# A change to a kernel

A Trainium2 kernel in raw Bass. Each change is traced through the code before it is run; then its result is given, and at the end why.

## The inputs

From the reference program:

~~~python
D_MODEL = 1024
BATCH = 1
SEQ = 512
DEPTH = 2
CHUNK = 64
HEAD_DIM = 64
ATT_HEADS = 6
ATT_WIDTH = ATT_HEADS * HEAD_DIM
ATT_LEFT_CHUNKS = 8
ATT_BAND = (ATT_LEFT_CHUNKS + 1) * CHUNK
REL_CLIP = 128
CONV_WIDTH = D_MODEL // 4
CONV_KERNEL = 31
RET_HEADS = 6
RET_WIDTH = RET_HEADS * HEAD_DIM
D_MIX = ATT_WIDTH + CONV_WIDTH + RET_WIDTH
D_IN = 3 * ATT_WIDTH + 2 * CONV_WIDTH + 4 * RET_WIDTH
SPLITS = (ATT_WIDTH, 2 * ATT_WIDTH, 3 * ATT_WIDTH,
          3 * ATT_WIDTH + 2 * CONV_WIDTH,
          3 * ATT_WIDTH + 2 * CONV_WIDTH + RET_WIDTH,
          3 * ATT_WIDTH + 2 * CONV_WIDTH + 2 * RET_WIDTH,
          3 * ATT_WIDTH + 2 * CONV_WIDTH + 3 * RET_WIDTH)
D_FF = 4 * D_MODEL
ROPE_BASE = 10000.0
EPS = 1e-6
NEG_INF = -1e30
DEPTH_2 = 1
ATTN_PATTERNS = ((128, 1), (512, 4), (2048, 16))
N_PATTERNS = 3
HEADS_PER_PATTERN = 4
N_ATTN_HEADS = N_PATTERNS * HEADS_PER_PATTERN
ATTN_WIDTH = N_ATTN_HEADS * HEAD_DIM
Q_BLOCK = 128
REL_BUCKETS = 32
def setup_inputs(seed=0):
    out = dict(first_inputs(seed))
    for name, value in second_inputs(seed + 1).items():
        if name != "x":
            out[name + "_2"] = value
    return out
def setup_inputs(seed=0):
    import zlib
    import numpy as np
    out = dict(_drawn_inputs(seed))
    spreads = {}
    factors = {'norm_mlp_pre': 3.026,
     'norm_mlp_post': 3.213,
     'conv_ln_g': 3.414,
     'conv_ln_b': 3.704,
     'ffn1_norm_2': 8.0,
     'mix_norm_2': 8.0,
     'ssm_a_re_2': 64.0,
     'ssm_a_im_2': 58.008,
     'ssm_log_dt_2': 64.0,
     'ssm_b_re_2': 64.0,
     'ssm_b_im_2': 64.0,
     'ssm_c_re_2': 64.0,
     'ssm_c_im_2': 64.0,
     'rel_table_2': 2.776,
     'mem_norm_2': 8.0,
     'ffn2_norm_2': 24.754,
     'final_norm_2': 8.006}
    for name, (base, spread) in spreads.items():
        noise = np.random.default_rng([zlib.crc32(name.encode()), seed]).standard_normal(out[name].shape)
        drawn = base * np.exp(spread * noise) if base else spread * noise
        out[name] = __import__('jax').numpy.asarray(drawn.astype(out[name].dtype))
    for name, factor in factors.items():
        out[name] = (out[name] * factor).astype(out[name].dtype)
    return out
~~~

## The kernel

This version passes the check below. Parts that the changes do not touch are left out, as marked.

~~~python
from contextlib import ExitStack
import concourse.bass as bass
import numpy as np
from concourse import mybir
F32 = mybir.dt.float32
F32R = mybir.dt.float32r
I32 = mybir.dt.int32
ALU = mybir.AluOpType
ACT = mybir.ActivationFunctionType
AX_X = mybir.AxisListType.X
P = 128
SEQ = 512
TOKT = SEQ // P
DM = 1024
KD = DM // P
DEPTH = 2
HD = 64
# ... lines 18 to 57 left out
    def __init__(self, rows, cols, w, kt, kind, src="", group=None):
        self.rows, self.cols, self.w, self.kt, self.kind, self.src = rows, cols, w, kt, kind, src
        self.group = group
def number(pieces, tok_tiles=None):
    units = 0
# ... lines 63 to 65 left out
        b.tiles = b.w // P if b.kind == "feat" else (tok_tiles[n] if tok_tiles else TOKT)
# ... lines 67 to 74 left out
        b.last = b.group is None or n + 1 == len(pieces) or pieces[n + 1].group != b.group
        b.g = len(groups) - 1
    for b in pieces:
        b.t0 = sum(groups[:b.g])
# ... lines 79 to 81 left out
class Turn:
    def __init__(self, i=0, dn=0, du=0, dt=0):
        self.i, self.dn, self.du, self.dt = i, dn, du, dt
    def n(self, v):
        return v + self.i * self.dn
    def loads(self, n):
        return (n // 2 + 1) * 16 + self.i * (self.dn * 8)
    def u(self, v):
        return v + self.i * self.du
    def t(self, v):
        return v + self.i * self.dt
ONCE = Turn()
# ... lines 94 to 111 left out
    for half in range(2):
# ... lines 113 to 168 left out
def build(nc, ins, outs):
    A = ins
    plan1 = layer_pieces()
    plan2, AT2 = third_pieces()
    with ExitStack() as ctx:
        def at(name, shape, dt, kb):
            return nc.alloc_sbuf_tensor_at(name, shape, dt, offset=BASE + int(kb * 1024))
# ... lines 176 to 181 left out
        x_sb = at("x_sb", [P, KD, SEQ], F32, 48)
        h_hi = at("h_hi", [P, KD, SEQ], F32R, 64)
        h_lo = at("h_lo", [P, KD, SEQ], F32R, 80)
        FZ = 96
        OZ = FZ + 88
        out_sb = at("out_sb", [P, KD, SEQ], F32, OZ)
        CZ = OZ + 16
        ident = at("ident_sb", [P, P], F32, CZ)
        ones = at("ones_sb", [P, P], F32, CZ + 0.5)
        head_ones = at("head_ones_sb", [P, P], F32, CZ + 1)
        swap = at("swap_sb", [P, P], F32, CZ + 1.5)
# ... lines 193 to 204 stand in the diff
        rv = at("rv", [P, TOKT, RET_W], F32, FZ + 18)
        rg = at("rg", [P, 3, SEQ], F32, FZ + 24)
        rqk = at("rqk", [P, 6, SEQ], F32, FZ + 30)
        ca = at("ca", [P, 2, SEQ + PAD], F32, FZ + 42)
# ... lines 209 to 226 left out
        f_hi = at("f_hi", [P, 16, SEQ], F32R, FZ)
        f_lo = at("f_lo", [P, 16, SEQ], F32R, FZ + 32)
        sq_f = at("sq_f", [P, KD, SEQ], F32, FZ + 64)
        tt = at("tt", [P, 4, SEQ], F32, FZ + 80)
        part = at("part", [P, KD, SEQ], F32, 64)
        bank = [ctx.enter_context(nc.psum_tensor(f"gemm{i}", [P, SEQ], F32)) for i in range(4)]
        s_ps = [ctx.enter_context(nc.psum_tensor(f"score{i}", [P, SEQ], F32)) for i in range(2)]
        t_ps = ctx.enter_context(nc.psum_tensor("turned", [P, SEQ], F32))
        o_ps = ctx.enter_context(nc.psum_tensor("mixed", [P, SEQ], F32))
# ... lines 236 to 240 left out
            return flat.rearrange("h (p n) -> p h n", n=width - 1)[:, :, 0:cols]
        consts_in, x_in, table_in, rows_out = sem("consts_in"), sem("x_in"), sem("table_in"), sem("rows_out")
        eps_set, picked, picked_out, eps_made = sem("eps_set"), sem("picked"), sem("picked_out"), sem("eps_made")
        t5_rep = nc.dram_tensor("t5_rep", [PATTERNS, SLOTS, P, ROW], F32, kind="Internal").ap()
# ... lines 245 to 251 stand in the diff
                 "ret_ps", "ret_sc_s", "ret_mix", "ret_out", "y_hi", "f_sq", "f_hi_s", "f_ready", "part_done", "act_own"]
        S = {n: sem(n) for n in names}
        w_in_s = [S["w_in0"], S["w_in1"]]
        def view(buf, b):
            return buf[:, b.slot, 0:b.kt * b.w].rearrange("p (k c) -> p k c", k=b.kt)
        def load_block(sp, src, b, t=ONCE):
            if b.n >= 2:
                sp.wait_ge(S["w_rounded"], t.n(b.n - 1))
                sp.wait_ge(S["w_rest"], t.n(b.n - 1))
            size = b.kt * b.w
            sp.dma_start(w_raw[:, b.slot, 0:size], src[t.n(b.n), :, 0:size]).then_inc(w_in_s[b.slot], 16)
        def round_block(act, plan, n, t=ONCE, whole=False):
# ... lines 264 to 267 left out
            if n >= 2:
                act.wait_ge(S["units"], t.u(plan[n - 2].u1))
            size = WSIZE if whole else b.kt * b.w
            act.activation(w_hi[:, b.slot, 0:size], w_raw[:, b.slot, 0:size], ACT.Copy).then_inc(S["w_rounded"], 1)
        def rest_block(dve, plan, n, t=ONCE, whole=False):
# ... lines 273 to 275 left out
            dve.wait_ge(S["w_rounded"], t.n(n + 1))
            size = WSIZE if whole else b.kt * b.w
            dve.tensor_tensor(w_lo[:, b.slot, 0:size], w_raw[:, b.slot, 0:size],
                              w_hi[:, b.slot, 0:size].bitcast(F32), ALU.subtract).then_inc(S["w_rest"], 1)
        def product(pe, b, hi, lo, t=ONCE, ready=None, k0=None, width=SEQ, tokens=None, between=None):
            tokens = tokens or (lambda m: lambda a: a[:, m * P:(m + 1) * P])
            pe.wait_ge(S["w_rest"], t.n(b.n + 1))
            k0 = b.k0 if k0 is None else k0
            wh, wl = view(w_hi, b), view(w_lo, b)
            for m in range(b.tiles):
                if b.first and b.free:
                    pe.wait_ge(S["g_free"], t.t(b.free))
                for k in range(b.kt):
                    if ready is not None and m == 0:
                        pe.wait_ge(S["h_ready"], ready + k + 1)
                    if b.kind == "feat":
                        c = slice(m * P, (m + 1) * P)
                        dst = bank[b.bank + m][:, 0:width]
                        trio = ((wh[:, k, c], hi[:, k0 + k, :]), (wh[:, k, c], lo[:, k0 + k, :]),
                                (wl[:, k, c], hi[:, k0 + k, :]))
                    else:
                        pick = tokens(m)
                        dst = bank[b.bank + m // 2][:, (m % 2) * 256:(m % 2) * 256 + b.w]
                        h, r = pick(hi[:, k, :]), pick(lo[:, k, :])
                        trio = ((h, wh[:, k, :]), (h, wl[:, k, :]), (r, wh[:, k, :]))
                    for j, (lhs, rhs) in enumerate(trio):
                        mm = pe.matmul(dst, lhs, rhs, start=b.first and k == 0 and j == 0,
                                       stop=b.last and k == b.kt - 1 and j == 2)
                mm.then_inc(S["units"], 1)
                if between:
                    between(m)
# ... lines 307 to 310 left out
        def head_start(engine):
# ... lines 312 to 314 left out
            else:
                engine.sem_inc(S["w_rounded" if engine is nc.scalar else "w_rest"], 2)
        def load_next(sp, q, src, n=0):
            if n:
                sp.wait_ge(S["w_rounded"], n - 1 + q)
                sp.wait_ge(S["w_rest"], n - 1 + q)
            sp.dma_start(w_raw[:, q, :], src).then_inc(w_in_s[q], 16)
        def round_next(act, q, plan=()):
            act.wait_ge(w_in_s[q], (len(plan) // 2 + 1) * 16)
            if plan:
                act.wait_ge(S["units"], plan[len(plan) - 2 + q].u1)
            act.activation(w_hi[:, q, :], w_raw[:, q, :], ACT.Copy).then_inc(S["w_rounded"], 1)
        def rest_next(dve, q, n=0):
# ... lines 328 to 343 stand in the diff
            mm.then_inc(S["norm_turned"], 1)
            pe.wait_ge(S["norm_inv"], i)
            for q in range(n // P):
                mm = pe.matmul(t_ps[:, P * q:P * q + P], inverse[:, q:q + 1].broadcast_to([P, P]), ident[:],
                               start=True, stop=True)
            mm.then_inc(S["norm_spread"], 1)
        def norm_rooted(act, i, n=SEQ):
            act.wait_ge(S["norm_sum"], i)
            act.activation(rs[0:1, 0:n], o_ps[0:1, 0:n], ACT.Sqrt, scale=1.0 / DM,
                           bias=eps_c[0:1, 0:1]).then_inc(S["norm_root"], 1)
        def norm_inverse(dve, i, n=SEQ):
            dve.wait_ge(S["norm_turned"], i)
            dve.reciprocal(inverse[:, 0:n // P], o_ps[:, 0:n // P]).then_inc(S["norm_inv"], 1)
            dve.wait_ge(S["norm_spread"], i)
        def norm_scale(dve, i, k, src, dst, gain, n=SEQ):
            dve.scalar_tensor_tensor(out=dst[:, k, :], in0=src[:, k, :], scalar=gain[:, k:k + 1], in1=t_ps[:, 0:n],
                                     op0=ALU.mult, op1=ALU.mult).then_inc(S["normed"], 1)
        def split_hi(act, i, j, src, wait_sem, wait_base, hi=h_hi):
            for k in range(KD):
                act.wait_ge(wait_sem, wait_base + k + 1)
                act.activation(hi[:, k, :], src[:, k, :], ACT.Copy).then_inc(S["norm_hi"], 1)
        def pre_norm_dve(dve, i, j, gain, n=SEQ, src=x_sb, tmp=out_sb, hi=h_hi, lo=h_lo):
            if i:
                norm_inverse(dve, i, n)
            for k in range(KD + 1):
                if k < KD:
                    norm_scale(dve, i, k, src, tmp, gain, n)
                if k:
                    dve.wait_ge(S["norm_hi"], KD * j + k)
                    dve.tensor_tensor(lo[:, k - 1, :], tmp[:, k - 1, :], hi[:, k - 1, :].bitcast(F32),
                                      ALU.subtract).then_inc(S["h_ready"], 1)
        def post_norm_dve(dve, i, gain, base):
            norm_inverse(dve, i)
            for k in range(KD + 1):
                if k < KD:
                    norm_scale(dve, i, k, out_sb, out_sb, gain)
                if k:
                    dve.wait_ge(S["normed"], KD * i + k)
                    dve.tensor_tensor(x_sb[:, k - 1, :], x_sb[:, k - 1, :], out_sb[:, k - 1, :],
                                      ALU.add).then_inc(S["x_done"], 1)
        gains = {n: par[:, 8 * i:8 * i + 8] for i, n in enumerate(("mix_pre", "mix_post", "mlp_pre", "mlp_post"))}
# ... lines 385 to 387 left out
        W_OUT = 14
        UP = [18, 34]
        DOWN = [26, 42]
        PAIRS = RET_HEADS // 2
        LN = [(ones, (3, 4), CONV_W)] + [(head_ones, (5 + p,), HD) for p in range(PAIRS)]
# ... lines 393 to 399 left out
        with nc.Block() as block:
# ... lines 401 to 408 left out
            def _(pe):
# ... lines 410 to 414 left out
                norm_total(pe, 1, out_sb)
            @block.sync
            def _(sp):
                sp.dma_start(one_hot[:], A["c_one_hot"]).then_inc(table_in, 16)
                sp.wait_ge(eps_set, 1)
                sp.dma_start(table[0:BUCKETS, :], A["rel_table"]).then_inc(table_in, 16)
                sp.dma_start(x_sb[:], A["x"].rearrange("(k p) t -> p k t", p=P)).then_inc(x_in, 16)
                for dst, src in ((ident, "c_ident"), (ones, "c_ones"), (head_ones, "c_head_ones"), (swap, "c_swap")):
# ... lines 423 to 428 stand in the diff
                norm_squares(act, 1, x_sb, out_sb)
                act.wait_ge(eps_made, 1)
                norm_rooted(act, 1)
                for q in range(2):
                    round_next(act, q)
            @block.vector
            def _(dve):
                dve.memset(eps_c[:], EPS).then_inc(eps_made, 1)
                dve.memset(quarter[:], np.pi / 2)
# ... lines 438 to 444 left out
        with nc.Fori(0, DEPTH) as layer:
            with nc.Block() as block:
                @block.sync
                def _(sp):
                    sp.dma_start(par[:, 0:100], A["par1"][layer]).then_inc(S["par_in"], 16)
                    src = layer_weights[layer]
                    head_start(sp)
                    sp.dma_start(bias_rep, A["att_bias_rows"][layer].unsqueeze(1).broadcast_to(
                        [ATT_HEADS, P, BIAS_ROW])).then_inc(S["bias_rep_s"], 16)
                    sp.wait_ge(S["bias_rep_s"], 16)
                    for dst, s in ((cos_t[:], A["c_cos"]), (sin_t[:], A["c_sin"]),
                                   (decay_t[:], A["c_decay"]), (bias_t[:], skewed(bias_rep, BIAS_ROW, SEQ))):
                        sp.dma_start(dst, s).then_inc(S["tab_in"], 16)
                    for b in plan1[2:N_IN]:
                        load_block(sp, src, b)
                    with sp.Fori(0, (len(plan1) - N_IN) // 2) as i:
                        for b in plan1[N_IN:N_IN + 2]:
# ... lines 462 to 467 stand in the diff
                        mat, tiles, _ = LN[j]
                        for q, m in enumerate(tiles):
                            mm = pe.matmul(t_ps[:], mat[:], out_sb[:, m, :], start=q == 0, stop=q == len(tiles) - 1)
                        mm.then_inc(S["ln_mean"], 1)
                    def layer_norm_var(j):
                        mat, tiles, _ = LN[j]
                        pe.wait_ge(S["ln_sq_s"], sum(len(LN[q][1]) for q in range(j + 1)))
                        for q, m in enumerate(tiles):
                            mm = pe.matmul(t_ps[:], mat[:], sq_tile(m), start=q == 0, stop=q == len(tiles) - 1)
                        mm.then_inc(S["ln_var"], 1)
# ... lines 478 to 481 left out
                    for b in plan1[:N_IN]:
                        product(pe, b, h_hi, h_lo, ready=0 if b.n == 0 else None)
                        if b.n == ROTARY_AT:
                            pe.wait_ge(S["g_free"], plan1[9].t0 + 2)
# ... lines 486 to 502 left out
                    def turn(s):
# ... lines 504 to 507 left out
                        for j in range(q + 1):
                            mm = pe.transpose(turn_bank[s % 2][:, P * j:P * j + P], probs[:, s % 4, P * j:P * j + P],
                                              ident[:])
                        mm.then_inc(S["turned_ps"], 1)
                    def mix(s):
# ... lines 513 to 517 left out
                        for j in range(q + 1):
                            mm = pe.matmul(o_ps[r, P * q:P * q + P], av[:, j, HD * h:HD * h + HD],
                                           probs_t[:, s % 2, P * j:P * j + P], start=j == 0, stop=j == q)
                        mm.then_inc(S["mixed_ps"], 1)
                    n = len(steps)
                    pe.wait_ge(S["g_free"], plan1[N_IN].t0)
# ... lines 524 to 562 left out
                            layer_norm_var(p)
                    pe.wait_ge(S["ret_out"], PAIRS)
                    pe.wait_ge(S["ln_root"], PAIRS)
                    layer_norm_mean(PAIRS)
# ... lines 567 to 573 stand in the diff
                        for b in plan1[first.n:first.n + 2]:
                            product(pe, b, h_hi, h_lo, ready=2 * KD if b.n == UP[0] else None)
                        with pe.Fori(0, 3) as i:
# ... lines 577 to 586 stand in the diff
                    head_start(act)
                    split_hi(act, 0, 0, out_sb, S["normed"], 0)
                    def evacuate(b, dst, func=ACT.Copy):
                        for m in range(b.tiles):
                            act.wait_ge(S["units"], b.u0 + (m + 1 if b.kind == "feat" else m // 2 * 2 + 2))
                            act.activation(dst(m), tile_of(b, m), func).then_inc(S["g_free"], 1)
                    act.wait_ge(rows_out, 16 * PATTERNS)
                    def layer_norm_sq(j):
                        _, tiles, width = LN[j]
                        before = sum(len(LN[q][1]) for q in range(j))
                        for q, m in enumerate(tiles):
                            act.wait_ge(S["centred"], before + q + 1)
                            act.activation(sq_tile(m), out_sb[:, m, :], ACT.Square).then_inc(S["ln_sq_s"], 1)
# ... lines 600 to 623 left out
                    for q in range(2):
                        act.wait_ge(S["ln_done"], q + 1)
                        act.activation(out_sb[:, 3 + q, :], out_sb[:, 3 + q, :], ACT.Silu).then_inc(S["act_own"], 1)
                    steps = [(h, q) for h in range(ATT_HEADS) for q in range(TOKT)]
                    n = len(steps)
                    for s in range(n + 3):
# ... lines 630 to 643 left out
                        if s >= 3 and (s - 2) % (2 * TOKT) == 0:
                            pair = (s - 2) // (2 * TOKT)
                            act.wait_ge(S["mixed_ps"], 2 * TOKT * pair)
                            act.activation(out_sb[:, pair - 1, :], o_ps[:], ACT.Copy).then_inc(S["att_out"], 1)
                    def split_mixed(k):
                        act.activation(h_hi[:, k, :], out_sb[:, k, :], ACT.Copy).then_inc(S["norm_hi"], 1)
# ... lines 650 to 653 left out
                    for p in range(PAIRS):
                        act.wait_ge(S["ret_mix"], 2 * TOKT * (p + 1))
                        act.activation(out_sb[:, 5 + p, :], o_ps[:], ACT.Copy).then_inc(S["ret_out"], 1)
                        layer_norm_sq(1 + p)
                        layer_norm_root(1 + p)
                        if p:
                            act.wait_ge(S["ln_done"], 2 + p)
                            split_mixed(4 + p)
# ... lines 662 to 670 stand in the diff
                    split_hi(act, 2, 2, out_sb, S["normed"], 2 * KD)
                    for half in range(2):
                        first = plan1[UP[half]]
                        with act.Fori(0, 4) as i:
                            t = Turn(i, dn=2, du=4, dt=4)
                            for b in plan1[first.n:first.n + 2]:
                                j = b.n - first.n
                                for m in range(2):
                                    act.wait_ge(S["units"], t.u(b.u0 + m + 1))
                                    act.activation(tt[:, 2 * j + m, :], tile_of(b, m), ACT.Relu).then_inc(S["g_free"], 1)
                                for m in range(2):
                                    act.wait_ge(S["f_sq"], 16 * half + i * 4 + (2 * j + m + 1))
                                    act.activation(f_hi[:, i * 4 + (2 * j + m), :], tt[:, 2 * j + m, :],
                                                   ACT.Copy).then_inc(S["f_hi_s"], 1)
                                round_block(act, plan1, b.n + 2, t)
                        def down(t, dst):
                            for b in plan1[DOWN[half]:DOWN[half] + 4]:
                                if b.last:
                                    for m in range(2):
                                        act.wait_ge(S["units"], t.u(b.u0 + m + 1))
# ... lines 691 to 703 stand in the diff
                    norm_rooted(act, 4)
                    round_next(act, 1, plan1)
                @block.vector
                def _(dve):
                    own = [0]
                    def step(instruction):
                        own[0] += 1
# ... lines 711 to 718 stand in the diff
                        if j == 0:
                            ins = dve.tensor_scalar(acc, ca[:, q, 0:SEQ], conv_w[:, q, 0:1], conv_b[:, q:q + 1],
                                                    ALU.mult, ALU.add)
                        else:
                            dve.wait_ge(S["taps"], t - 1)
                            ins = dve.scalar_tensor_tensor(out=acc, in0=ca[:, q, j:j + SEQ],
# ... lines 725 to 736 left out
                    def centre(j):
                        _, tiles, width = LN[j]
# ... lines 739 to 743 left out
                    def layer_norm(j):
                        _, tiles, width = LN[j]
                        dve.wait_ge(S["ln_root"], j + 1)
                        step(dve.reciprocal(ln_rs(j), ln_rs(j)))
                        for q, m in enumerate(tiles):
# ... lines 749 to 752 left out
                            else:
                                ins = dve.tensor_tensor(out_sb[:, m, :], out_sb[:, m, :], rg[:, j - 1, :], ALU.mult)
                            ins.then_inc(S["ln_done"], 1)
                    per = -(-TAP_OPS // TAP_SLOTS)
                    for b in plan1[:N_IN]:
                        rest_block(dve, plan1, b.n + 2)
                        at_slot = b.n - (ROTARY_AT - TAP_SLOTS)
                        if at_slot == 0:
                            dve.wait_ge(S["g_free"], plan1[1].t0 + 2)
# ... lines 762 to 769 left out
                        if b.n == ROTARY_AT:
                            centre(0)
                            dve.wait_ge(S["tab_in"], 64)
# ... lines 773 to 834 left out
                    for half in range(2):
# ... lines 836 to 855 left out
                        else:
                            for i in range(2):
                                t = Turn(i, dn=4, du=8, dt=4)
                                for b in plan1[DOWN[1]:DOWN[1] + 4]:
                                    rest_block(dve, plan1, b.n + 2, t)
                                    if b.last:
                                        for m in range(2):
                                            k = i * 4 + (b.n - DOWN[1]) // 2 * 2 + m
                                            dve.wait_ge(S["g_free"], t.t(b.t0 + m + 1))
                                            dve.tensor_tensor(out_sb[:, k, :], out_sb[:, k, :], part[:, k, :],
                                                              ALU.add).then_inc(S["part_done"], 1)
# ... lines 867 to 871 left out
        g_hi = at("g_hi", [P, F2T, SEQ], F32R, FZ)
        g_lo = at("g_lo", [P, F2T, SEQ], F32R, FZ + 44)
# ... lines 874 to 905 left out
        turn2_bank = [t_ps, o_ps]
# ... lines 907 to 914 left out
        yx_hi = at("yx_hi", [P, 4, SEQ], F32R, FZ + 40)
        yx_lo = at("yx_lo", [P, 4, SEQ], F32R, FZ + 48)
        ya_hi = at("ya_hi", [P, 2, SEQ], F32R, FZ + 56)
        ya_lo = at("ya_lo", [P, 2, SEQ], F32R, FZ + 60)
# ... lines 919 to 924 stand in the diff
        gains2 = {n: par2[:, 8 * i:8 * i + 8] for i, n in enumerate(("ffn1", "mem", "mix", "ffn2", "final"))}
        a_re, a_im, log_dt = (par2[:, 40 + 16 * i:56 + 16 * i] for i in range(3))
        ssm_d = par2[:, 88:92]
        names2 = ["par2_in", "mem_in", "bc_in", "time_in", "mat_zero", "mats", "turns_a", "turns_s", "fract", "fract_low", "phased",
# ... lines 929 to 932 left out
                  "x2_done", "g2", "g2_hi", "g2_s", "final_s", "stored"]
# ... lines 934 to 940 left out
        def slot_of(b, m):
            half, left = divmod(m + 1, b.tiles // 2)
# ... lines 943 to 960 left out
        with nc.Block() as block:
            @block.sync
            def _(sp):
                src = A["w"][DEPTH * n1:]
                sp.dma_start(par2[:, 0:92], A["par2"]).then_inc(S["par2_in"], 16)
# ... lines 966 to 974 left out
                sp.wait_ge(S["units"], plan2[AT2["mk"] - 1].u1)
                sp.dma_start(mem_sb[:], A["mem"].rearrange("(k p) t -> p k t", p=P)).then_inc(S["mem_in"], 16)
# ... lines 977 to 1008 left out
            def _(pool):
# ... lines 1010 to 1048 left out
                pool.wait_ge(S["normed"], 3 * KD)
# ... lines 1050 to 1059 left out
                own = [0]
                def step(instruction):
                    own[0] += 1
                    instruction.then_inc(S["pool_own"], 1)
                    pool.wait_ge(S["pool_own"], own[0])
# ... lines 1065 to 1077 left out
            def _(pe):
                def ffn(name, g_base, ready):
                    up, down = AT2[name + "_up"], AT2[name + "_down"]
                    for b in plan2[up:up + 2]:
                        product(pe, b, h_hi, h_lo, ready=ready if b.n == up else None)
                    with pe.Fori(0, 10) as i:
# ... lines 1084 to 1092 stand in the diff
                    product(pe, b, m_hi, m_lo, ready=KD if b.n == AT2["mk"] else None, width=MEM)
                norm_total(pe, 2, out_sb)
                for b in plan2[AT2["u"]:AT2["q"]]:
                    product(pe, b, h_hi, h_lo, ready=2 * KD if b.n == AT2["u"] else None)
                def turn_b(s):
# ... lines 1098 to 1100 left out
                    for j in range(2):
                        mm = pe.transpose(t_ps[:, P * j:P * j + P], b_mat[:, s % 4, j, :], ident[:])
                    mm.then_inc(S["turned_b"], 1)
                def scan_in(s):
# ... lines 1105 to 1107 left out
                    for j in range(2):
                        mm = pe.matmul(s_ps[j][:], b_turned[:, s % 2, P * j:P * j + P], u_sb[:, s // 4, :],
                                       start=True, stop=True)
                    mm.then_inc(S["bu_ps"], 1)
                def scan_out(s):
# ... lines 1113 to 1116 left out
                    for j in range(2):
                        mm = pe.matmul(o_ps[:], c_mat[:, s % 4, j, :], state[:, s % 2, j, :],
                                       start=s % 4 == 0 and j == 0, stop=s % 4 == 3 and j == 1)
                    mm.then_inc(S["y_ps"], 1)
                turn_b(0)
                pe.wait_ge(S["g_free"], plan2[AT2["q"]].t0)
# ... lines 1123 to 1136 left out
                pe.wait_ge(S["g_free"], plan2[AT2["gates"]].t0)
# ... lines 1138 to 1146 left out
                def turn2(s):
# ... lines 1148 to 1151 left out
                    for j in range(size // P):
                        mm = pe.transpose(turn2_bank[s % 2][:, P * j:P * j + P], row2[:, s % 3, P * j:P * j + P],
                                          ident[:])
                    mm.then_inc(S["s2_turn_ps"], 1)
                def mix2(s):
# ... lines 1157 to 1164 left out
                    for j in range(size // P):
                        last = j == size // P - 1
# ... lines 1167 to 1189 left out
                def turn_x(s):
# ... lines 1191 to 1193 left out
                    for j in range(MEMT):
                        mm = pe.transpose(turn2_bank[n % 2][:, P * j:P * j + P], row2[:, n % 3, P * j:P * j + P],
                                          ident[:])
                    mm.then_inc(S["s2_turn_ps"], 1)
                def mix_x(s):
# ... lines 1199 to 1206 left out
                    for j in range(MEMT):
                        mm = pe.matmul(bank[h % 2][:, P * i:P * i + P], mv[:, j, P * h:P * h + P],
                                       row2_t[:, n % 2, P * j:P * j + P], start=j == 0, stop=j == MEMT - 1)
                    mm.then_inc(S["s2_mix"], 1)
# ... lines 1211 to 1219 left out
                           "xattn_up": (yx_hi, yx_lo)}
                for b in plan2[AT2["gates"]:AT2["w_out2"]]:
                    hi, lo = sources.get(GATES[(b.n - AT2["gates"]) % 7], (h_hi, h_lo))
                    product(pe, b, hi, lo)
# ... lines 1224 to 1232 stand in the diff
                    for m in range(b.tiles):
                        act.wait_ge(S["units"], b.u0 + (m + 1 if b.kind == "feat" else m // 2 * 2 + 2))
                        act.activation(dst(m), tile_of(b, m, width), func, scale=scale).then_inc(S["g_free"], 1)
                def ffn(name, g_base):
                    up, down = AT2[name + "_up"], AT2[name + "_down"]
                    s_base = 0 if name == "ffn1" else F2T + 2
                    with act.Fori(0, 11) as i:
                        t = Turn(i, dn=2, du=4, dt=4)
                        for b in plan2[up:up + 2]:
# ... lines 1242 to 1244 left out
                            for m in range(2):
                                act.wait_ge(S["units"], t.u(b.u0 + m + 1))
                                act.activation(swi[:, 2 * j + m, :], tile_of(b, m),
                                               (ACT.Silu, ACT.Copy)[j]).then_inc(S["g_free"], 1)
                            if j:
                                for m in range(2):
                                    act.wait_ge(S["g2"], g_base + i * 2 + (m + 1))
                                    act.activation(g_hi[:, i * 2 + m, :], swi[:, m, :],
                                                   ACT.Copy).then_inc(S["g2_hi"], 1)
                            round_block(act, plan2, b.n + 2, t)
                    def down_pair(i):
                        for q in range(2):
                            for b in plan2[down + 4 * q:down + 4 * q + 4]:
                                t = Turn(i, dn=8, du=16, dt=4)
                                if b.last:
                                    for m in range(2):
                                        act.wait_ge(S["units"], t.u(b.u0 + m + 1))
# ... lines 1262 to 1267 stand in the diff
                    else:
                        for i in range(2):
                            down_pair(i)
                head_start(act)
                split_hi(act, 0, 0, out_sb, S["normed"], 0)
                ffn("ffn1", 0)
                act.wait_ge(S["mem_in"], 16)
                norm_squares(act, 1, mem_sb, mem_t)
                norm_rooted(act, 1, MEM)
                split_hi(act, 1, 1, mem_t, S["normed"], KD, hi=m_hi)
                for b in plan2[AT2["mk"]:AT2["u"]]:
                    if b.kind == "feat":
                        evacuate(b, lambda m: mk[:, 2 * (b.n - AT2["mk"]) + m, :], width=MEM)
                    else:
                        evacuate(b, lambda m: mv[:, m, 256 * (b.n - AT2["mv"]):256 * (b.n - AT2["mv"]) + 256])
                    round_block(act, plan2, b.n + 2)
                norm_squares(act, 2, x_sb, out_sb, wait=(S["x2_done"], 0))
                norm_rooted(act, 2)
                act.wait_ge(S["units"], plan2[AT2["u"] - 1].u1)
# ... lines 1287 to 1317 left out
                for b in plan2[AT2["q"]:AT2["gates"]]:
                    for m in range(b.tiles):
# ... lines 1320 to 1323 left out
                        src = tile_of(b, m)
                        if b.n < AT2["v"]:
# ... lines 1326 to 1328 left out
                            src = src.rearrange("p (m r) -> p m r", r=r) if r > 1 else src
# ... lines 1330 to 1394 left out
                for src, dst, tiles in ((u_sb, ys_hi, 4), (yx, yx_hi, 4), (ya, ya_hi, 2)):
                    for k in range(tiles):
                        act.activation(dst[:, k, :], src[:, k, :], ACT.Copy).then_inc(S["split2"], 1)
                act.wait_ge(S["rest2"], 10)
                for b in plan2[AT2["gates"]:AT2["w_out2"]]:
                    p, j = divmod(b.n - AT2["gates"], 7)
                    func = ACT.Sigmoid if GATES[j] in ("glu_b", "gate0", "gate1", "gate2") else ACT.Copy
                    evacuate(b, lambda m: gate_tile(j, m), func)
                    if j == 6:
                        for m in range(2):
                            act.wait_ge(S["merged"], 2 * p + m + 1)
# ... lines 1406 to 1418 stand in the diff
                own = [0]
                def step(instruction):
                    own[0] += 1
                    instruction.then_inc(S["dve_own"], 1)
                    dve.wait_ge(S["dve_own"], own[0])
                def add_part(k):
                    dve.tensor_tensor(x_sb[:, k, :], x_sb[:, k, :], part[:, k, :], ALU.add).then_inc(S["x2_done"], 1)
                def ffn(name, g_base):
                    up, down = AT2[name + "_up"], AT2[name + "_down"]
                    dve.sem_inc(S["g2_s"], 2)
                    with dve.Fori(0, 11) as i:
                        t = Turn(i, dn=2, du=4, dt=4)
                        for b in plan2[up:up + 2]:
                            if b.n > up:
                                for m in range(2):
                                    dve.wait_ge(S["g_free"], t.t(b.t0 + m + 1))
# ... lines 1435 to 1442 left out
                    def down_pair(i):
                        for q in range(2):
                            for b in plan2[down + 4 * q:down + 4 * q + 4]:
                                t = Turn(i, dn=8, du=16, dt=4)
                                rest_block(dve, plan2, b.n + 2, t, whole=b.n + 2 >= down + 8)
                                if b.last:
                                    for m in range(2):
                                        k = i * 4 + (2 * q + m)
                                        dve.wait_ge(S["g_free"], t.t(b.t0 + m + 1))
                                        add_part(k)
                    if name == "ffn1":
                        with dve.Fori(0, 2) as i:
                            down_pair(i)
                    else:
# ... lines 1457 to 1464 stand in the diff
                    rest_block(dve, plan2, b.n + 2)
                pre_norm_dve(dve, 2, 2, gains2["mix"])
                row = lambda i: sp_[:, i, :]
                dve.wait_ge(S["coef_a"], 1)
# ... lines 1469 to 1649 left out
                for b in plan2[AT2["gates"]:AT2["w_out2"]]:
                    p, j = divmod(b.n - AT2["gates"], 7)
                    dve.wait_ge(S["g_free"], b.t0 + 2)
                    for m in range(2):
# ... lines 1654 to 1656 left out
                        elif j in (4, 6):
                            step(dve.tensor_tensor(gate_tile(j, m), gate_tile(j, m), gate_tile(j - 1, m), ALU.mult))
                            ins = dve.tensor_tensor(total, total, gate_tile(j, m), ALU.add)
# ... lines 1660 to 1689 left out
def columns(v):
    return v.reshape(-1, P).T
# ... lines 1692 to 1699 left out
def constants():
    half = HD // 2
# ... lines 1702 to 1725 left out
    return {
        "c_one_hot": one_hot,
        "c_time": np.tile(np.arange(SEQ, dtype=np.float32), (P, 1)),
# ... lines 1729 to 1736 left out
def laid_out(a):
# ... lines 1738 to 1743 left out
    for l in range(DEPTH):
        cw = a["conv_w"][l].T.reshape(2, P, TAPS).transpose(1, 0, 2).reshape(P, 2 * TAPS)
        par.append(np.concatenate(
            [columns(a[n][l]) for n in ("norm_mix_pre", "norm_mix_post", "norm_mlp_pre", "norm_mlp_post")]
            + [cw] + [columns(a[n][l]) for n in ("conv_b", "conv_ln_g", "conv_ln_b")], axis=1))
    out["par1"] = np.stack(par)
    at = np.clip(SEQ - 1 - np.arange(SEQ + P - 1), -REL_CLIP, REL_CLIP) + REL_CLIP
    out["att_bias_rows"] = a["attn_rel_bias"][:, :, at]
    out["rel_table"] = a["rel_table_2"]
    plan2, _ = third_pieces()
    third = packed(plan2, ("ffn1_in", a["ffn1_w_in_2"][0]), ("ffn1_down", a["ffn1_w_down_2"][0]),
                       ("w_kv", a["xattn_w_kv_2"][0]), ("w_in2", a["w_in_2"][0]), ("w_glu", a["ssm_w_glu_2"][0]),
                       ("w_attn_up", a["attn_w_up_2"][0]), ("w_xattn_up", a["xattn_w_up_2"][0]),
# ... lines 1757 to 1762 stand in the diff
                              a["final_norm_2"])]
        + [states(a["ssm_a_re_2"][0]), states(a["ssm_a_im_2"][0]), states(log_dt),
           columns(a["ssm_d_2"][0].reshape(-1))], axis=1)
    out["ssm_bc"] = np.stack([states(a["ssm_b_re_2"][0]), states(a["ssm_b_im_2"][0]),
# ... lines 1767 to 1770 left out
def kernel(**inputs):
    import concourse.bacc as _bacc
    from concourse.bass_utils import run_bass_kernel_spmd as _run
    arrays = {n: np.ascontiguousarray(v) for n, v in laid_out({n: np.asarray(v) for n, v in inputs.items()}).items()}
    nc = _bacc.Bacc("TRN2", target_bir_lowering=False, num_devices=1)
    ins = {n: nc.dram_tensor(f"in_{n}", v.shape, F32, kind="ExternalInput").ap() for n, v in arrays.items()}
# ... lines 1777 to 1780 left out
~~~

## The check

Each version is built for the chip and then run in the instruction-level simulator with its race detector on. The run must end, and the outputs must be finite and agree with the reference within bounds. A version can fail by a data race, a semaphore race, a deadlock, NaN or inf, wrong values, a read of memory that it has not written, or a refusal by the build. The simulator fills memory that was never written with NaN and refuses most reads of bytes that still belong to an earlier tile. The race detector takes semaphore waits and drains, with what follows from them, as order. Queue order serves between TensorE's matmuls and transposes, except in the row-tile case below; on another engine it does not order a compute instruction's write after an earlier compute instruction's read, whatever the distance. It also counts as data races, when nothing orders them, two engines on one PSUM bank and 32-partition quadrant, reads included; two matmuls from different row tiles of one tiling mode into one bank and quadrant; and two Pool instructions in which different Q7 cores both read or both write the same 16 partitions, the cores being counted from each operand's start partition. A wait on an engine's compute instruction covers its earlier compute instructions. Most reads of SBUF or PSUM bytes last written under another tensor's name are refused, padding included.

## Change 1, to the kernel above

~~~diff
--- before.py
+++ after.py
@@ -193,12 +193,14 @@
         rs = at("rs", [P, SEQ], F32, CZ + 2)
         n1 = len(plan1)
         layer_weights = A["w"][0:DEPTH * n1].rearrange("(l n) p c -> l n p c", l=DEPTH)
+        next_gains = A["first_gains"][1:]
         next_weights = A["w"][n1:n1 + DEPTH * n1].rearrange("(l n) p c -> l n p c", l=DEPTH)
         par = at("par_sb", [P, 128], F32, CZ + 4)
         tiny = at("tiny", [P, 64], F32, CZ + 4.5)
         inverse = tiny[:, 32:32 + TOKT]
         eps_c = at("eps_c", [P, 1], F32, CZ + 4.75)
         quarter = at("quarter", [P, 1], F32, CZ + 4.8125)
+        first_gain = at("first_gain", [P, KD], F32, CZ + 4.875)
         par2 = at("par2_sb", [P, 96], F32, CZ + 5)
         qk = at("qk", [P, 6, SEQ], F32, FZ)
         av = at("av", [P, TOKT, ATT_W], F32, FZ + 12)
@@ -245,7 +247,7 @@
         table = at("table_sb", [BUCKETS + 1, PATTERNS * SLOTS], F32, FZ)
         one_hot = at("one_hot_sb", [BUCKETS + 1, PATTERNS, ROW], F32, FZ + 1)
         row_sb = at("row_sb", [SLOTS, PATTERNS, ROW], F32, FZ + 6)
-        names = ["w_in0", "w_in1", "w_rounded", "w_rest", "units", "g_free", "par_in", "bias_rep_s", "tab_in", "squares",
+        names = ["w_in0", "w_in1", "w_rounded", "w_rest", "units", "g_free", "gain_in", "par_in", "bias_rep_s", "tab_in", "squares",
                  "norm_sum", "norm_root", "norm_turned", "norm_inv", "norm_spread", "normed", "norm_hi", "h_ready", "x_done", "dve_own",
                  "centred", "maxed", "glu", "taps", "ln_mean", "ln_sq_s", "ln_var", "ln_root", "ln_done", "rot_ps", "rot_cos", "rot_done",
                  "score_ps", "biased", "exped", "inverted", "scaled", "turned_ps", "turned", "mixed_ps", "att_out",
@@ -328,16 +330,19 @@
             dve.wait_ge(S["w_rounded"], n + q + 1)
             dve.tensor_tensor(w_lo[:, q, :], w_raw[:, q, :], w_hi[:, q, :].bitcast(F32),
                               ALU.subtract).then_inc(S["w_rest"], 1)
-        def norm_squares(act, i, src, sq, wait=None, count=KD, own=None, act_src=False):
-            for k in range(KD):
+        def norm_squares(act, i, src, sq, wait=None, tiles=range(KD)):
+            for k in tiles:
                 if wait is not None:
                     act.wait_ge(wait[0], wait[1] + k + 1)
                 act.activation(sq[:, k, :], src[:, k, :], ACT.Square).then_inc(S["squares"], 1)
-        def norm_total(pe, i, sq, n=SEQ):
-            for k in range(KD):
-                pe.wait_ge(S["squares"], KD * (i - 1) + k + 1)
-                mm = pe.matmul(o_ps[:, 0:n], ones[:], sq[:, k, :], start=k == 0, stop=k == KD - 1)
-            mm.then_inc(S["norm_sum"], 1)
+        def norm_add(pe, i, sq, k, n=SEQ):
+            pe.wait_ge(S["squares"], KD * (i - 1) + k + 1)
+            mm = pe.matmul(o_ps[:, 0:n], ones[:], sq[:, k, :], start=k == 0, stop=k == KD - 1)
+            if k == KD - 1:
+                mm.then_inc(S["norm_sum"], 1)
+        def norm_total(pe, i, sq, n=SEQ, done=0):
+            for k in range(done, KD):
+                norm_add(pe, i, sq, k, n)
             pe.wait_ge(S["norm_root"], i)
             for q in range(n // P):
                 mm = pe.matmul(o_ps[:, q:q + 1], rs[0:1, P * q:P * q + P], ones[0:1, 0:1], start=True, stop=True)
@@ -423,6 +428,8 @@
                     sp.dma_start(dst[:], A[src]).then_inc(consts_in, 16)
                 for q in range(2):
                     load_next(sp, q, A["w"][q])
+                sp.dma_start(first_gain[:], A["first_gains"][0]).then_inc(S["gain_in"], 16)
+                sp.wait_ge(S["gain_in"], 16)
             @block.scalar
             def _(act):
                 act.wait_ge(x_in, 16)
@@ -462,6 +469,9 @@
                             load_block(sp, src, b, Turn(i, dn=2))
                     for q in range(2):
                         load_next(sp, q, next_weights[layer][q], n1)
+                    sp.wait_ge(S["normed"], KD)
+                    sp.dma_start(first_gain[:], next_gains[layer]).then_inc(S["gain_in"], 16)
+                    sp.wait_ge(S["gain_in"], 16)
                 @block.tensor
                 def _(pe):
                     def layer_norm_mean(j):
@@ -567,7 +577,10 @@
                     layer_norm_var(PAIRS)
                     for b in plan1[W_OUT:W_OUT + 4]:
                         product(pe, b, h_hi, h_lo, ready=KD if b.n == W_OUT else None)
-                    norm_total(pe, 1, sq_f)
+                        for k in range(2 * (b.n - W_OUT) - 2, 2 * (b.n - W_OUT)):
+                            if k >= 0:
+                                norm_add(pe, 1, sq_f, k)
+                    norm_total(pe, 1, sq_f, done=KD - 2)
                     norm_total(pe, 2, out_sb)
                     for half in range(2):
                         first = plan1[UP[half]]
@@ -577,10 +590,18 @@
                             for b in plan1[first.n + 2:first.n + 4]:
                                 product(pe, b, h_hi, h_lo, Turn(i, dn=2, du=4, dt=4))
                         pe.wait_ge(S["f_ready"], 16 * (half + 1))
-                        with pe.Fori(0, 2) as i:
-                            for b in plan1[DOWN[half]:DOWN[half] + 4]:
-                                product(pe, b, f_hi, f_lo, Turn(i, dn=4, du=8, dt=4))
-                    norm_total(pe, 3, sq_f)
+                        if half == 0:
+                            with pe.Fori(0, 2) as i:
+                                for b in plan1[DOWN[0]:DOWN[0] + 4]:
+                                    product(pe, b, f_hi, f_lo, Turn(i, dn=4, du=8, dt=4))
+                    for i in range(2):
+                        for b in plan1[DOWN[1]:DOWN[1] + 4]:
+                            product(pe, b, f_hi, f_lo, Turn(i, dn=4, du=8, dt=4))
+                            k = 4 * i + (b.n - DOWN[1]) // 2 * 2 - 2
+                            if b.last and k >= 0:
+                                for q in range(2):
+                                    norm_add(pe, 3, sq_f, k + q)
+                    norm_total(pe, 3, sq_f, done=KD - 2)
                     norm_total(pe, 4, sq_f)
                 @block.scalar
                 def _(act):
@@ -662,9 +683,10 @@
                     act.wait_ge(S["ln_done"], 5)
                     split_mixed(7)
                     for b in plan1[W_OUT:W_OUT + 4]:
-                        evacuate(b, lambda m: out_sb[:, 2 * (b.n - W_OUT) + m, :])
+                        k = 2 * (b.n - W_OUT)
+                        evacuate(b, lambda m: out_sb[:, k + m, :])
+                        norm_squares(act, 1, out_sb, sq_f, wait=(S["g_free"], plan1[W_OUT].t0), tiles=(k, k + 1))
                         round_block(act, plan1, b.n + 2)
-                    norm_squares(act, 1, out_sb, sq_f, wait=(S["g_free"], plan1[W_OUT].t0))
                     norm_rooted(act, 1)
                     norm_squares(act, 2, x_sb, out_sb, wait=(S["x_done"], 0))
                     norm_rooted(act, 2)
@@ -691,13 +713,17 @@
                                         act.activation(dst[:, t.i * 4 + (b.n - DOWN[half]) // 2 * 2 + m, :],
                                                        tile_of(b, m), ACT.Copy).then_inc(S["g_free"], 1)
                                 round_block(act, plan1, b.n + 2, t)
+                                if half and b.last:
+                                    k = t.i * 4 + (b.n - DOWN[half]) // 2 * 2 - 2
+                                    if k >= 0:
+                                        norm_squares(act, 3, out_sb, sq_f, wait=(S["part_done"], 0), tiles=(k, k + 1))
                         if half == 0:
                             with act.Fori(0, 2) as i:
                                 down(Turn(i, dn=4, du=8, dt=4), out_sb)
                         else:
                             for i in range(2):
                                 down(Turn(i, dn=4, du=8, dt=4), part)
-                    norm_squares(act, 3, out_sb, sq_f, wait=(S["part_done"], 0))
+                    norm_squares(act, 3, out_sb, sq_f, wait=(S["part_done"], 0), tiles=(KD - 2, KD - 1))
                     norm_rooted(act, 3)
                     round_next(act, 0, plan1)
                     norm_squares(act, 4, x_sb, sq_f, wait=(S["x_done"], KD))
@@ -711,8 +737,8 @@
                         instruction.then_inc(S["dve_own"], 1)
                         dve.wait_ge(S["dve_own"], own[0])
                     head_start(dve)
+                    pre_norm_dve(dve, 0, 0, first_gain)
                     dve.wait_ge(S["par_in"], 16)
-                    pre_norm_dve(dve, 0, 0, gains["mix_pre"])
                     def tap(t):
                         q, j = t % 2, t // 2
                         acc = out_sb[:, 3 + q, :]
@@ -919,6 +945,7 @@
         mg_hi = at("mg_hi", [P, KD, SEQ], F32R, FZ + 64)
         mg_lo = at("mg_lo", [P, KD, SEQ], F32R, FZ + 80)
         gate_a = at("gate_a", [P, 12, SEQ], F32, FZ)
+        mix_sq = at("mix_sq", [P, KD, SEQ], F32, FZ)
         gate_b = at("gate_b", [P, 2, SEQ], F32, FZ + 96)
         def gate_tile(j, m):
             return gate_a[:, 2 * j + m, :] if j < 6 else gate_b[:, m, :]
@@ -1084,9 +1111,18 @@
                         for b in plan2[up + 2:up + 4]:
                             product(pe, b, h_hi, h_lo, Turn(i, dn=2, du=4, dt=4))
                     pe.wait_ge(S["g2_s"], g_base + F2T + 2)
-                    with pe.Fori(0, 2) as i:
-                        for b in plan2[down:down + 8]:
-                            product(pe, b, g_hi, g_lo, Turn(i, dn=8, du=16, dt=4))
+                    if name == "ffn1":
+                        with pe.Fori(0, 2) as i:
+                            for b in plan2[down:down + 8]:
+                                product(pe, b, g_hi, g_lo, Turn(i, dn=8, du=16, dt=4))
+                    else:
+                        for i in range(2):
+                            for b in plan2[down:down + 8]:
+                                product(pe, b, g_hi, g_lo, Turn(i, dn=8, du=16, dt=4))
+                                k = 4 * i + (b.n - down) // 4 * 2 - 2
+                                if b.last and k >= 0:
+                                    for q in range(2):
+                                        norm_add(pe, 4, out_sb, k + q)
                 ffn("ffn1", 0, 0)
                 norm_total(pe, 1, mem_t, MEM)
                 for b in plan2[AT2["mk"]:AT2["u"]]:
@@ -1224,9 +1260,12 @@
                 pe.wait_ge(S["mg_s"], KD)
                 for b in plan2[AT2["w_out2"]:AT2["ffn2_up"]]:
                     product(pe, b, mg_hi, mg_lo)
-                norm_total(pe, 3, out_sb)
+                    for k in range(2 * (b.n - AT2["w_out2"]) - 2, 2 * (b.n - AT2["w_out2"])):
+                        if k >= 0:
+                            norm_add(pe, 3, mix_sq, k)
+                norm_total(pe, 3, mix_sq, done=KD - 2)
                 ffn("ffn2", F2T + 2, 3 * KD)
-                norm_total(pe, 4, out_sb)
+                norm_total(pe, 4, out_sb, done=KD - 2)
             @block.scalar
             def _(act):
                 def evacuate(b, dst, func=ACT.Copy, scale=1.0, width=SEQ, m0=0):
@@ -1262,6 +1301,10 @@
                                         act.activation(part[:, i * 4 + (2 * q + m), :], tile_of(b, m), ACT.Copy,
                                                        scale=0.5).then_inc(S["g_free"], 1)
                                 round_block(act, plan2, b.n + 2, t, whole=b.n + 2 >= down + 8)
+                                if name == "ffn2" and b.last:
+                                    k = 4 * i + 2 * q - 2
+                                    if k >= 0:
+                                        norm_squares(act, 4, x_sb, out_sb, wait=(S["x2_done"], 2 * KD), tiles=(k, k + 1))
                     if name == "ffn1":
                         with act.Fori(0, 2) as i:
                             down_pair(i)
@@ -1406,13 +1449,16 @@
                             act.activation(mg_hi[:, 2 * p + m, :], gate_tile(1, m), ACT.Copy).then_inc(S["mg_hi_s"], 1)
                     round_block(act, plan2, b.n + 2)
                 for b in plan2[AT2["w_out2"]:AT2["ffn2_up"]]:
-                    evacuate(b, lambda m: part[:, 2 * (b.n - AT2["w_out2"]) + m, :])
+                    k = 2 * (b.n - AT2["w_out2"])
+                    evacuate(b, lambda m: part[:, k + m, :])
                     round_block(act, plan2, b.n + 2)
-                norm_squares(act, 3, x_sb, out_sb, wait=(S["x2_done"], KD))
+                    if k:
+                        norm_squares(act, 3, x_sb, mix_sq, wait=(S["x2_done"], KD), tiles=(k - 2, k - 1))
+                norm_squares(act, 3, x_sb, mix_sq, wait=(S["x2_done"], KD), tiles=(KD - 2, KD - 1))
                 norm_rooted(act, 3)
                 split_hi(act, 3, 3, out_sb, S["normed"], 3 * KD)
                 ffn("ffn2", F2T)
-                norm_squares(act, 4, x_sb, out_sb, wait=(S["x2_done"], 2 * KD))
+                norm_squares(act, 4, x_sb, out_sb, wait=(S["x2_done"], 2 * KD), tiles=(KD - 2, KD - 1))
                 norm_rooted(act, 4)
             @block.vector
             def _(dve):
@@ -1457,8 +1503,8 @@
                         for i in range(2):
                             down_pair(i)
                 head_start(dve)
+                pre_norm_dve(dve, 0, 0, first_gain)
                 dve.wait_ge(S["par2_in"], 16)
-                pre_norm_dve(dve, 0, 0, gains2["ffn1"])
                 ffn("ffn1", 0)
                 pre_norm_dve(dve, 1, 1, gains2["mem"], MEM, mem_sb, mem_t, m_hi, m_lo)
                 for b in plan2[AT2["mk"]:AT2["u"]]:
@@ -1757,6 +1803,7 @@
                        ("w_out2", a["w_out_2"][0]), ("ffn2_in", a["ffn2_w_in_2"][0]),
                        ("ffn2_down", a["ffn2_w_down_2"][0]))
     out["w"] = np.concatenate(layers + [third])
+    out["first_gains"] = np.stack([columns(v) for v in (*a["norm_mix_pre"], a["ffn1_norm_2"][0])])
     log_dt = np.broadcast_to(a["ssm_log_dt_2"][0][:, None], (SSM_W // SSM_G, SSM_N))
     out["par2"] = np.concatenate(
         [columns(v) for v in (a["ffn1_norm_2"][0], a["mem_norm_2"][0], a["mix_norm_2"][0], a["ffn2_norm_2"][0],
~~~

### Trace

1. Hunks in order.
- `next_gains = A["first_gains"][1:]`, and SBUF tensor `first_gain` [P, 8] at CZ+4.875.
- Semaphore `gain_in` added to `names`.
- `norm_squares` gets `tiles`; `norm_add` is split out of `norm_total`, which gets `done`. Semaphores `squares`, `norm_sum`; bank `o_ps`.
- First block: DMA of `first_gains[0]` on sync, with a wait.
- Layer, sync: wait `normed` >= 8, DMA of the next gain, wait.
- Layer, PE: adds interleaved in W_OUT and in DOWN[1]; DOWN[1] unrolled.
- Layer, ACT: squares interleaved to match, into `sq_f`.
- Layer, DVE: the pre-norm uses `first_gain` ahead of the `par_in` wait.
- Last block: `mix_sq` [P, 8, SEQ] at FZ; PE adds in w_out2 and in ffn2 down, ACT squares to match, DVE pre-norm with `first_gain`.
- Host: `first_gains` is a stack of two `norm_mix_pre` rows and `ffn1_norm_2`.

2. Space for `first_gain`. CZ+4.875 KiB is byte 4992 past CZ, and 8 floats end at 5024. `quarter` sits at 4928 with 4 bytes, and `par2` starts at 5120. `tiny` covers 4608 to 4864, and `par` ends at 4608. No overlap.

3. Gain values. `columns(v)` gives [128, 8] and the stack gives [3, 128, 8]. Layer 0 reads entry 0, loaded by the first block. `next_gains[0]` is entry 1, for layer 1. `next_gains[1]` is entry 2, `ffn1_norm_2`, which the last block uses. `DEPTH` is 2, so the slice has exactly two entries. The values replace `gains["mix_pre"]` and `gains2["ffn1"]` with the same numbers.

4. Can the new DMA overwrite a gain still being read? The readers are the eight `norm_scale` instructions of `pre_norm_dve(dve, 0, 0, first_gain)`, each incrementing `normed`. Sync waits `normed` >= 8, so all eight are complete. Later norms use `gains[...]`. The DMA is followed by `sp.wait_ge(S["gain_in"], 16)`, the full count that the Trainium skill's DMA page asks for, so the data lands before sync leaves the block.

5. Does `gain_in` restart at 0 each turn? The clearing lines are left out. `par_in` is in the same list, gets 16 per layer and is awaited at 16 in both layers, and `split_hi` waits `normed` from base 0 each layer. The names in this list are therefore reset. The increment is awaited by sync before the block ends, so no clear overlaps it.

6. The later `par_in` wait. DVE reads no `par` in the pre-norm now, and `conv_w` and the rest come after the wait. An ACT or Pool reader that relied on `normed` for `par` would be exposed, but the printed ACT code before the DVE's later signals only copies. Any Pool lines that would read `par2` are left out.

7. W_OUT on PE, with b.n = 14..17. At 14 the range is (-2, 0), so no add. At 15: k = 0, 1. At 16: 2, 3. At 17: 4, 5. Then `done=KD - 2` gives 6, 7. Start occurs at k = 0, stop at 7, and `norm_sum` is incremented once. ACT at b = 14 evacuates tiles 0, 1, then squares them after `g_free` t0+1 and t0+2, which it has raised itself. `squares` 1 and 2 need only units of block 14.

8. A cycle here? After product 15, PE waits `squares` 2. ACT then has only units of 14 to meet. At 17, PE waits `squares` 6, raised after the evacuation of 16, whose units precede it. `round_block(b.n + 2)` waits for units of b.n itself, already issued. ACT rounding comes slightly later than before, but nothing ahead of it waits on PE adds. No cycle.

9. What else lies in `sq_f` (FZ+64..80) when ACT writes it early? Product 14 waited `h_ready` through 2*KD, so DVE had finished the mixed split, and PE's earlier reads precede its unit increments. ACT's wait on those units brings both in. W_OUT reads `h_hi` and `h_lo` at 64..96, below FZ. Disjoint.

10. `o_ps` as an accumulator across other products: its last reader before is ACT's `ret_out` copy, and PE waited `ret_out` PAIRS. The gemm products write `bank[...]`, each a separate 2 KiB bank, so their `start` clears no bits of `o_ps`; the Trainium skill's PSUM page confines the clear to the bank written. Nobody reads `o_ps` until `norm_sum`.

11. DOWN[1]. `b.last` falls at 43 and 45. Turn 0: k = -2, then 0. Turn 1: k = 2, then 4. The tail adds 6, 7. ACT's formula gives the same k, and the waits are `squares` 17..24. At 45 in turn 0, ACT waits `part_done` 1 and 2. DVE raises them at 43 after `rest_block(45)` and `g_free` of tiles 0, 1, all earlier. At 43 in turn 1, ACT waits `part_done` 3, 4, from DVE at 45 in turn 0, whose `rest_block(47)` needs the rounding ACT did just before. It clears.

12. Does `t.i` stay an integer where it is compared? For half 0 it is a register, but `if half and b.last` stops first. Half 1 uses `range(2)`. PE's `f_ready` wait for half 1 remains inside the loop over `half`, ahead of the unrolled products. `sq_f` is disjoint from `f_hi` (FZ..32), `f_lo` (32..64) and `tt` (80..88).

13. w_out2. `mix_sq` at FZ..16 aliases `gate_a`. ACT writes it at the second block, after units of w_out2 products, which PE issued after `mg_s` >= KD; every merged tile is then finished. The products read `mg_hi` (FZ+64..80) and `mg_lo` (80..96), so `out_sb` (88..104) would have collided, but FZ..16 does not. PE reads `mix_sq` under the name ACT wrote. `g_hi` overwrites FZ only after `norm_spread` 3 and the new products.

14. w_out2 waits. ACT at k = 2 squares tiles 0, 1 after `x2_done` KD+1, KD+2, before it evacuates block 2. This holds if DVE adds tiles 0, 1 within its block loop. If DVE first did every `rest_block`, it would wait on a rounding that ACT has not reached. The DVE loop lies in left-out lines 1660 to 1689. No printed line shows the bad shape, and ffn's DVE loop adds at each group. Open, but not a finding.

15. ffn2 down. `b.last` at down+3 and down+7 gives PE k = -2, 0, 2, 4, and ACT's `4 * i + 2 * q - 2` agrees. `squares` runs 25..32, and `x2_done` is 2*KD plus k+1. DVE's `add_part(k)` follows `g_free` of the previous group. `out_sb` starts at FZ+88, where `g_lo` ends (44+44). The hidden `swi` is dead by then: DVE's adds follow its own up loop. `x_sb` tiles squared are not written again before the final norm.

16. `norm_squares` lost `count`, `own` and `act_src`; every printed call omits them.

17. Weighing. The counts, tiles and banks agree everywhere printed. The riskiest new access is ACT's early write of `mix_sq` over `gate_a`, closed by `pe.wait_ge(S["mg_s"], KD)` ahead of the products whose units ACT awaits. The remaining doubt is a hang in w_out2 through the unseen DVE loop, and a reader of `par2` in unseen lines. The forecast is that the version passes.

Verdict before the run: it passes the check (chance of passing: 83 in 100).

### Result

The version passed the check.

## Why change 1 passed

A near version read memory that it had not written, or went out of bounds:

~~~text
RuntimeError: Attempt to read data for sbuf tensor mg_lo_4789 (id: 96) accessed memory that's potentially conflicting with
  - out_sb_55 (line 175, 
~~~

From that version to this one:

~~~diff
--- before.py
+++ after.py
@@ -946,4 +946,5 @@
         mg_lo = at("mg_lo", [P, KD, SEQ], F32R, FZ + 80)
         gate_a = at("gate_a", [P, 12, SEQ], F32, FZ)
+        mix_sq = at("mix_sq", [P, KD, SEQ], F32, FZ)
         gate_b = at("gate_b", [P, 2, SEQ], F32, FZ + 96)
         def gate_tile(j, m):
@@ -1262,6 +1263,6 @@
                     for k in range(2 * (b.n - AT2["w_out2"]) - 2, 2 * (b.n - AT2["w_out2"])):
                         if k >= 0:
-                            norm_add(pe, 3, out_sb, k)
-                norm_total(pe, 3, out_sb, done=KD - 2)
+                            norm_add(pe, 3, mix_sq, k)
+                norm_total(pe, 3, mix_sq, done=KD - 2)
                 ffn("ffn2", F2T + 2, 3 * KD)
                 norm_total(pe, 4, out_sb, done=KD - 2)
@@ -1453,6 +1454,6 @@
                     round_block(act, plan2, b.n + 2)
                     if k:
-                        norm_squares(act, 3, x_sb, out_sb, wait=(S["x2_done"], KD), tiles=(k - 2, k - 1))
-                norm_squares(act, 3, x_sb, out_sb, wait=(S["x2_done"], KD), tiles=(KD - 2, KD - 1))
+                        norm_squares(act, 3, x_sb, mix_sq, wait=(S["x2_done"], KD), tiles=(k - 2, k - 1))
+                norm_squares(act, 3, x_sb, mix_sq, wait=(S["x2_done"], KD), tiles=(KD - 2, KD - 1))
                 norm_rooted(act, 3)
                 split_hi(act, 3, 3, out_sb, S["normed"], 3 * KD)
~~~

The easiest break is the square buffer of norm 3. The adds now run between the `w_out2` products, so ACT writes squares while `product(pe, b, mg_hi, mg_lo)` is still to come for later blocks.

`out_sb` stands at `OZ = FZ + 88` and takes 16 KiB, FZ+88 to FZ+104. `mg_lo` takes FZ+80 to FZ+96. Tiles 0 to 3 of `out_sb` are therefore tiles 4 to 7 of `mg_lo`.

The near version squared into `out_sb`. The simulator refused the read of `mg_lo`, naming `out_sb` as the conflicting tensor. The check's rule decides this: most reads of bytes last written under another tensor's name are refused, that of this matmul operand among them. The overlap itself comes from the code.

`mix_sq = at("mix_sq", [P, KD, SEQ], F32, FZ)` moves the squares to FZ..FZ+16, clear of `mg_hi` and `mg_lo`. Those bytes belong to `gate_a`, which is dead by then: PE passes `pe.wait_ge(S["mg_s"], KD)` before the first `w_out2` product, and ACT's evacuations wait on `units` from those products.

In the older order `norm_total(pe, 3, out_sb)` followed all four products, and the squares followed all four evacuations. That order protected `out_sb` there.

On a chip. No chip run of this version is shown, and a pass in the simulator leaves that open.

The trace in hindsight. The forecast was right. Step 13 decided it: it placed `mg_lo` at 80..96 and `out_sb` at 88..104 and said the latter "would have collided", which is what the near run shows. 

Step 14 rested on the left-out DVE loop; the pass settles that no hang arises there. Step 6 left the unseen readers of `par` and `par2` open; the run reported no fault from them. Step 5 inferred the reset of `gain_in` from `par_in`, and step 15 took `swi` as dead without its printed place; the pass supports both.

To carry over. When partial sums of squares are moved between the products they used to follow, compare the byte range of the square buffer with every operand that the remaining products still read, and find the wait that ends the use of whatever the buffer aliases.
